# A change to a kernel

A Trainium2 kernel in Tile for eight cores. Each change is traced through the code before it is run; then its result is given, and at the end why.

## The inputs

From the reference program:

~~~python
D_MODEL = 1024
BATCH = 1
SEQ = 4096
DEPTH = 1
HEAD_DIM = 64
MIX_WIDTH = D_MODEL
ATTN_WIDTH = MIX_WIDTH // 2
ATTN_Q_HEADS = ATTN_WIDTH // HEAD_DIM
ATTN_KV_HEADS = 2
KV_WIDTH = ATTN_KV_HEADS * HEAD_DIM
WINDOW = 128
ATTN_BLOCK = 128
RWKV_WIDTH = MIX_WIDTH // 4
RWKV_HEADS = RWKV_WIDTH // HEAD_DIM
DECAY_LORA = 64
ICLR_LORA = 64
RWKV_LN_EPS = 64e-5
GLA_VAL_WIDTH = MIX_WIDTH // 4
GLA_HEADS = 4
GLA_VAL_DIM = GLA_VAL_WIDTH // GLA_HEADS
GLA_KEY_WIDTH = GLA_VAL_WIDTH // 2
GLA_KEY_DIM = GLA_KEY_WIDTH // GLA_HEADS
GLA_GATE_LORA = 16
GLA_GATE_NORMALIZER = 16.0
GLA_CHUNK = 64
IN_SPLITS = (ATTN_WIDTH, KV_WIDTH, KV_WIDTH, ATTN_WIDTH,
             3 * RWKV_WIDTH, RWKV_WIDTH,
             GLA_KEY_WIDTH, GLA_KEY_WIDTH, GLA_VAL_WIDTH, GLA_VAL_WIDTH)
IN_WIDTH = 2 * ATTN_WIDTH + 2 * KV_WIDTH + 4 * RWKV_WIDTH + 2 * GLA_KEY_WIDTH + 2 * GLA_VAL_WIDTH
NORM_EPS = 1e-6
kernel_name = "hybrid_swa_rwkv7_gla_parallel_heads"
~~~

The reference program's inputs, by name, type and shape, before any split over the cores:

~~~text
x: bfloat16 [1, 4096, 1024]
c: bfloat16 [1, 1024]
ada_w: bfloat16 [1, 1024, 3072]
ada_b: bfloat16 [1, 3072]
norm_pre: bfloat16 [1, 1024]
norm_post: bfloat16 [1, 1024]
w_in: bfloat16 [1, 1024, 3072]
w_out: bfloat16 [1, 1024, 1024]
attn_sinks: bfloat16 [1, 8]
rwkv_mu_rkv: bfloat16 [1, 768]
rwkv_mu_w: bfloat16 [1, 1024]
rwkv_mu_a: bfloat16 [1, 1024]
rwkv_w0: bfloat16 [1, 256]
rwkv_w1: bfloat16 [1, 1024, 64]
rwkv_w2: bfloat16 [1, 64, 256]
rwkv_a0: bfloat16 [1, 256]
rwkv_a1: bfloat16 [1, 1024, 64]
rwkv_a2: bfloat16 [1, 64, 256]
rwkv_k_k: bfloat16 [1, 256]
rwkv_k_a: bfloat16 [1, 256]
rwkv_r_k: bfloat16 [1, 4, 64]
rwkv_ln_w: bfloat16 [1, 256]
rwkv_ln_b: bfloat16 [1, 256]
gla_gk1: bfloat16 [1, 1024, 16]
gla_gk2: bfloat16 [1, 16, 128]
gla_gk_b: bfloat16 [1, 128]
gla_norm_w: bfloat16 [1, 64]
~~~

## The kernel

This version passes the check below. Parts that the changes do not touch are left out, as marked.

~~~python
import numpy as np
import ml_dtypes
from concourse import mybir, bass
from concourse.libnrt import (
    PhysicalAddress,
    get_dma_mask_from_physical,
    logical_to_physical_core_id,
)
BF = mybir.dt.bfloat16
F32 = mybir.dt.float32
U16 = mybir.dt.uint16
A = mybir.AluOpType
AF = mybir.ActivationFunctionType
AX = mybir.AxisListType
GROUPS = [list(range(8))]
ALL = ("core_a", "core_b", "hbm")
NP_BF = ml_dtypes.bfloat16
def input_shard_spec():
    return {"ada_w": (None, None, ALL), "ada_b": (None, ALL)}
def _constants():
    t = np.arange(128)
    ident = np.eye(128)
# ... lines 23 to 72 left out
def _per_core():
    tab = np.zeros((8, 128, 12), np.float32)
    for c in range(8):
        tab[c, :, 0] = 1.0 if c > 0 else 0.0
        for j in range(1, 8):
            tab[c, :, j] = 1.0 if j == c else 0.0
    return tab
def kernel(tc, ins, outs, dbg=None):
# ... lines 81 to 92 left out
    V, S, P, PE = nc.vector, nc.scalar, nc.gpsimd, nc.tensor
# ... lines 94 to 98 left out
    ):
        S.preload_act_table_set("natural_log_exp_and_others")
        rot = [0]
        def bank(tag):
            if tag == "pB":
                rot[0] ^= 1
                tag = f"t{rot[0]}"
            return gr.tile([128, 512], F32, name=tag, tag=tag, bufs=2 if tag == "pA" else 1)
        def pair(p):
            if p == 2:
                return bank("t0"), bank("t1")
            if p == 3:
                return bank("pA"), bank("pA")
            return bank(f"w{p}a"), bank(f"w{p}b")
        def after(later, earlier):
            tc.add_manual_dep(later.ins, earlier.ins.name, mybir.DependencyInfo(mybir.DependencyClass.NoSync, mybir.DependencyReason.DATA), reason="table order")
        share = {
            "sga": "DBp", "att": "rrk", "un": "Pst", "sgr": "tha2", "sgg": "MT",
            "gkt": "lmid", "gg_row": "gnz", "gef": "eminus0", "ktok": "eminus1", "sgt": "QT", "jk": "Yl", "GT0": "at0", "GT1": "at1", "Yloc0": "kt0", "Yloc1": "kt1",
        }
        def sb(shape, dt, name, pool=ap):
            return pool.tile(shape, dt, name=name, tag=share.get(name, name))
# ... lines 121 to 125 left out
        def C(name):
            o, n = offs[name]
            return cst[:, o : o + n]
        arena = sb([128, 29696], BF, "arena", wp)
        W = {}
# ... lines 131 to 134 left out
        def win(k, col, n):
            for (lo, hi), t in W.items():
                if lo <= col and col + n <= hi:
                    return t[:, k, col - lo : col - lo + n]
# ... lines 139 to 141 left out
        TK = w_out_f[:, 0:4096].rearrange("p (a i n) -> p a i n", a=2, i=4)
        X = w_out_f[:, 4096:6144].rearrange("p (a i e n) -> p a i e n", a=2, i=4, e=2)
        GS = arena[:, 24576:28672].rearrange("p (a i n) -> p a i n", a=2, i=4)
# ... lines 145 to 183 left out
        def load_w(lo, hi, eng):
            for (a, b), t in W.items():
                if a <= lo and hi <= b:
                    return eng.dma_start(out=t[:, :, lo - a : hi - a], in_=w_src[:, :, lo:hi])
# ... lines 188 to 193 left out
        Z = sb([128, 2, 8, 4, 64], BF, "Z")
# ... lines 195 to 226 left out
        Q = nc.sync
        gate_dma = Q.dma_start(out=gk1[:], in_=ins["gla_gk1"][0].rearrange("(k p) n -> p k n", p=128))
        tc.add_manual_dep(gate_dma.ins, mine_inst.ins.name, mybir.DependencyInfo(mybir.DependencyClass.Sync, mybir.DependencyReason.DATA), reason="weights behind the broadcast")
        def load(*a_, **k_):
            d = Q.dma_start(*a_, **k_)
            after(d, gate_dma)
# ... lines 233 to 258 left out
        def par(nm, j=0):
            o, n = rb[nm]
            return pvb[:, o + j : o + j + 1]
        def parn(nm):
            o, n = rb[nm]
            return pvb[:, o : o + n]
# ... lines 265 to 281 left out
        for lo, hi in ((0, 2), (2, 5)):
# ... lines 283 to 290 left out
            for i in range(lo, hi):
                src = xt[:, i, :] if i < 4 else xh
                V.tensor_scalar_mul(xn[:, i, :], src, rsx[:, i : i + 1])
        tbanks = [bank("pA"), bank("pA"), bank("pB"), bank("pB"), *pair(0), *pair(1)]
        for k in range(8):
            ps = tbanks[k][:, :].bitcast(BF)
# ... lines 297 to 325 left out
        def project(col, n=128, rhs_lo=128, rhs_n=512):
            ps = bank("pA")
            for k in range(8):
                PE.matmul(ps[0:n, 0:rhs_n], win(k, col, n), hT[:, k, rhs_lo : rhs_lo + rhs_n], start=k == 0, stop=k == 7)
            return ps
        lastnle = []
        tanhs = []
        def tanh(o, i_, **kw):
            t = S.activation(o, i_, AF.Tanh, **kw)
            for l_ in lastnle:
                after(t, l_)
            tanhs.append(t)
        def shift_mix(j, o):
            col = 1280 + 128 * j
            ps = project(col)
            hp = bank("w1a")
            for k in range(8):
                PE.matmul(hp[:, 0:1], win(k, col, 128), hT[:, k, 127:128], start=k == 0, stop=k == 7)
            t1 = wk.tile([128, 514], BF, name="t1", tag="t1")
            mu = par("rwkv_mu_rkv", j)
            S.activation(t1[:, 2:514], ps[:], AF.Copy, scale=mu)
            S.activation(t1[:, 1:2], hp[:, 0:1], AF.Copy, scale=mu)
            V.scalar_tensor_tensor(o, ps[:], omu[:, j : j + 1], t1[:, 1:513], A.mult, A.add)
            return o
        rrk = sb([128, 4, 512], BF, "rrk")
# ... lines 351 to 359 left out
        def key(p):
# ... lines 361 to 363 left out
            sq = wk.tile([128, 512], BF, name="sq", tag="bA", bufs=3)
            P.tensor_tensor(sq[:], kraw[p], kraw[p], A.mult)
            ps = bank("w1b")
            PE.matmul(ps[:], blk2[:, p, :], sq[:], start=True, stop=True)
            ssk = wk.tile([128, 512], F32, name="ssk", tag="fA")
# ... lines 369 to 371 left out
            rn = wk.tile([128, 512], F32, name="rn", tag="fB")
# ... lines 373 to 378 left out
        key(0)
        ps = bank("pA")
        for k in range(8):
            PE.matmul(ps[:], lora_m[:, k, :], hT[:, k, 128:640], start=k == 0, stop=False)
# ... lines 383 to 390 left out
        rr, vv, rt, at, bt, kt, bonus = [], [], [], [], [], [], []
        def project_rv(p):
            rv.append((shift_mix(0 + p, rrk[:, p, :]), shift_mix(4 + p, sb([128, 512], BF, f"vv{p}")[:])))
        rv = []
        lws = []
        for p in range(2):
            ps = bank("pB")
            PE.matmul(ps[:], w2a[:, 0, 128 * p : 128 * p + 128], lmid[:], start=True, stop=True)
            lw = wk.tile([128, 512], F32, name="lw", tag="fA")
# ... lines 400 to 408 left out
        def prepare(p):
            lw = lws[p]
            bcum = wk.tile([128, 512], F32, name="bcum", tag="fB")
# ... lines 412 to 419 left out
            def chunks(ap_):
                return ap_.rearrange("p (c t) -> p c t", t=64)
# ... lines 422 to 429 left out
            am = wk.tile([128, 512], BF, name="am", tag="bB", bufs=3)
# ... lines 431 to 434 left out
            km = wk.tile([128, 512], BF, name="km", tag="bC", bufs=3)
# ... lines 436 to 439 left out
            rkk = wk.tile([128, 512], BF, name="rkk", tag="rkk")
# ... lines 441 to 448 left out
        def add_bonus(p, rkk):
            ps = bank("pA")
            PE.matmul(ps[:], hblk[:, p, :], rkk[:], start=True, stop=True)
            bo = sb([128, 512], BF, f"bonus{p}")
            V.tensor_mul(bo[:], ps[:], vv[p])
            bonus.append(bo)
        QT = sb([128, 2, 8, 64], BF, "QT")
        MT = sb([128, 2, 8, 128], BF, "MT")
        P.memset(MT[:], 0.0)
        Yl = sb([128, 2, 8, 64], BF, "Yl")
        def chunk_phase(p):
# ... lines 460 to 467 left out
            UA = wk.tile([128, 4, 2, 2, 64], BF, name="UA", tag=f"UA{p}", bufs=1)
            Tt = wk.tile([128, 4, 2, 64], BF, name="Tt", tag=f"Tt{p}", bufs=1)
            AkV = wk.tile([128, 4, 2, 64], BF, name="AkV", tag=f"AkV{p}", bufs=1)
            def tview(t):
                return t[:].rearrange("p (i e t) -> p i e t", i=4, e=2)
# ... lines 473 to 520 left out
            for c in range(2):
                qm, dy = (b_[:].rearrange("p (i n) -> p i n", i=4) for b_ in pair(p))
                sl = slice(64 * c, 64 * c + 64)
                for i in range(4):
                    for e in range(2):
                        es = slice(64 * e, 64 * e + 64)
                        W_ = X[sl, p, i, e, 0:64]
# ... lines 528 to 553 left out
        P.memset(Zq, 0.0)
        ps = bank("pA")
        for k in range(8):
            PE.matmul(ps[0:16, :], gk1[:, k, :], hT[:, k, 128:640], start=k == 0, stop=k == 7)
        gkm = xall_f[0:16, 3072:3584]
        S.copy(gkm, ps[0:16, :])
        ps = bank("pA")
        PE.matmul(ps[:], gk2[:], gkm, start=True, stop=True)
        gnz = sb([128, 512], F32, "gnz")
        V.tensor_scalar(gnz[:], ps[:], -1.0, ngkb[:], A.mult, A.add)
        gab = wk.tile([128, 512], F32, name="gab", tag="fA")
# ... lines 565 to 572 left out
        gb4 = gb[:].rearrange("p (i t) -> p i t", t=128)
        gd = wk.tile([128, 512], F32, name="gd", tag="fB")[:].rearrange("p (i t) -> p i t", t=128)
        V.tensor_tensor(gd, gb4, gb4[:, :, 63:64].to_broadcast([128, 4, 128]), A.subtract)
        V.tensor_scalar(gd, gd, 80.0, -80.0, A.min, A.max)
        gep = wk.tile([128, 512], BF, name="gep", tag="t1")
        gem = wk.tile([128, 512], BF, name="gem", tag="t1")
        gef = sb([128, 512], BF, "gef")
        gdd = sb([128, 6], F32, "gdd")
        V.tensor_copy(gdd[:, 0:1], gb4[:, 0, 63:64])
        V.tensor_tensor(gdd[:, 1:4], gb4[:, 1:4, 63], gb4[:, 0:3, 63], A.subtract)
        V.tensor_tensor(gdd[:, 4:5], gb4[:, 3, 127:128], gb4[:, 3, 63:64], A.subtract)
        V.tensor_copy(gdd[:, 5:6], gb4[:, 3, 127:128])
        gde = sb([128, 6], F32, "gde")
        gexp = [S.activation(gde[:], gdd[:], AF.Exp)]
        gexp.append(S.activation(gep[:], gd.rearrange("p i t -> p (i t)"), AF.Exp))
        gexp.append(S.activation(gem[:], gd.rearrange("p i t -> p (i t)"), AF.Exp, scale=-1.0))
        gexp.append(S.activation(gef[:], gb[:], AF.Exp))
        q_aug = xt[:].rearrange("p i d -> p (i d)").rearrange("p (h t) -> p h t", h=8)[0:69]
        nc.sync.dma_start(out=q_aug[64:69, :, :], in_=qal_d[:, :, :])
        idt = arena[:, 24576:25472].rearrange("p (j n) -> p j n", j=7)
        for j in range(7):
            P.tensor_scalar_mul(idt[:, j, :], C("ident"), tab[:, j + 1 : j + 2])
        for lo, n in ((0, 128), (128, 512)):
            ps = project(512, 128, lo, n)
            for g in range(2):
                S.copy(k_aug[0:64, g, lo : lo + n], ps[64 * g : 64 * g + 64, 0:n])
        def q_proj(g):
            ps = project(128 * g)
            for e in range(2):
                S.activation(q_aug[0:64, 2 * g + e, :], ps[64 * e : 64 * e + 64, :], AF.Copy, scale=0.125)
        q_proj(0)
        q_proj(1)
        Va = sb([128, 5, 128], BF, "Va")
        for i in range(5):
            ps = bank("pA")
            for k in range(8):
                PE.matmul(ps[:, 0:128], hT[:, k, 128 * i : 128 * i + 128], win(k, 640, 128), start=k == 0, stop=k == 7)
            S.copy(Va[:, i, :], ps[:, 0:128])
        dV = sb([128, 4, 128], BF, "dV")
        V.tensor_tensor(dV[:], Va[:, 1:5, :], Va[:, 0:4, :], A.subtract)
        q_proj(2)
        q_proj(3)
        sinks = sb([128, 8], F32, "sinks")
        sk = sb([128, 8], BF, "sk")
        V.memset(sk[:], 0.0)
        o, _ = rb["sinks"]
        V.tensor_copy(sk[0:8, :], C("ident")[0:8, 0:8])
        V.tensor_tensor(sk[0:8, :], sk[0:8, :], pvb[0:8, o : o + 1].to_broadcast([8, 8]), A.mult)
        ps = bank("pA")
        PE.matmul(ps[:, 0:8], ones_c[:], sk[:], start=True, stop=True)
        V.tensor_copy(sinks[:], ps[:, 0:8])
        nsinks = sb([128, 8], F32, "nsinks")
        V.tensor_scalar_mul(nsinks[:], sinks[:], -1.0)
        for p in range(2):
            add_bonus(p, rkks[p])
        xr_ = sb([128, 384], BF, "xchg_r")
        xchg = [xr_[:, 0:192], xr_[:, 192:384]]
        xchg_g = sb([128, 66], BF, "xchg_g")
        def scan(p, tag):
            V.tensor_copy(Pst[:, p, 0, 0:64], C("ident2"))
            for ch in range(8):
                ps = tag()
                PE.matmul(ps[:, 0:128], MT[:, p, ch, :], Pst[:, p, ch, :], start=True, stop=True)
                V.scalar_tensor_tensor(Pst[:, p, ch + 1, :], ps[:, 0:128], Dall[:, p, ch : ch + 1], DBp[:, p, ch, :], A.mult, A.add)
            for e in range(2):
                es = slice(64 * e, 64 * e + 64)
                V.tensor_copy(Mbd[es, p, es], Pst[es, p, 8, 0:64])
            ps = tag()
            PE.matmul(ps[:, 0:128], Mbd[:, p, :], C("ident"), start=True, stop=True)
            V.tensor_copy(xchg[p][:, 0:128], ps[:, 0:128])
            V.tensor_copy(xchg[p][:, 128:192], Pst[:, p, 8, 64:128])
        scan(0, lambda: bank("t0"))
        scan(1, lambda: bank("t1"))
        GT, Yloc = [], []
        for p in range(2):
            gp, yp = pair(2)
            for ch in range(8):
                for e in range(2):
                    es = slice(64 * e, 64 * e + 64)
                    cs = slice(64 * ch, 64 * ch + 64)
                    PE.matmul(gp[es, cs], Pst[es, p, ch, 0:64], QT[es, p, ch, :], start=True, stop=True)
                    PE.matmul(yp[es, cs], Pst[es, p, ch, 64:128], QT[es, p, ch, :], start=True, stop=True)
            g_ = sb([128, 512], BF, f"GT{p}")
            S.copy(g_[:], gp[:])
            y_ = sb([128, 512], BF, f"Yloc{p}")
            V.tensor_tensor(y_[:], yp[:], Yl[:, p, :, :].rearrange("p c t -> p (c t)"), A.add)
            GT.append(g_)
            Yloc.append(y_)
        un = sb([128, 4, 512], BF, "un")
        xa_r = xall_f[:, 0:3072].rearrange("p (r f) -> p r f", r=8)
        xa = [xa_r[:, :, 0:192], xa_r[:, :, 192:384]]
        xa_g = xall_f[:, 3072:3600].rearrange("p (r f) -> p r f", r=8)
        def exchange(dst, src):
            with tc.collective(replica_groups=GROUPS, shared_outs=[dst], sems=1) as cc:
                inc = cc.remote_dma_broadcast_einops(dst, src[:], remote_sem=cc.sems[0], repeat="R p f -> S p R f")
                cc.wait_inc(cc.sems[0], inc, acquire=[dst])
        exchange(xa_r, xr_)
        att = sb([128, 4, 512], BF, "att")
        exps = []
        table = [reload]
        def texp(*a_, **k_):
            t = S.activation(*a_, **k_)
            after(t, table[0])
            exps.append(t)
        def attend(i, g, cur, prv):
            for h4 in range(4):
                lq = q_aug[:, 4 * g + h4, 128 * i : 128 * i + 128]
                hs_ = slice(128 * h4, 128 * h4 + 128)
                PE.matmul(prv[:, hs_], lq, k_aug[:, g, 128 * i : 128 * i + 128], start=True, stop=True)
                PE.matmul(cur[:, hs_], lq, k_aug[:, g, 128 * i + 128 : 128 * i + 256], start=True, stop=True)
            V.copy_predicated(cur[:].rearrange("p (h t) -> p h t", h=4), prevm[:].unsqueeze(1).to_broadcast([128, 4, 128]), prv[:].rearrange("p (h t) -> p h t", h=4))
            nm = wk.tile([128, 4], F32, name="nm", tag="nm", bufs=4)
            V.tensor_reduce(nm[:], cur[:].rearrange("p (h t) -> p h t", h=4), AX.X, A.max)
            skg = sinks[:, 4 * g : 4 * g + 4]
            V.scalar_tensor_tensor(nm[:], nm[:], -1.0, nsinks[:, 4 * g : 4 * g + 4], A.mult, A.min)
            es_ = wk.tile([128, 4], F32, name="es", tag="es", bufs=4)
            V.tensor_tensor(es_[:], skg, nm[:], A.add)
            texp(es_[:], es_[:], AF.Exp)
            rs = wk.tile([128, 4], F32, name="rs", tag="rs", bufs=4)
            Pm = wk.tile([128, 512], BF, name="Pm", tag="bA", bufs=3)[:].rearrange("p (h t) -> p h t", h=4)
            for h4 in range(4):
                hs_ = slice(128 * h4, 128 * h4 + 128)
                texp(Pm[:, h4, :], cur[:, hs_], AF.Exp, bias=nm[:, h4 : h4 + 1], accum_out=rs[:, h4 : h4 + 1])
            def rest():
                V.tensor_tensor(rs[:], rs[:], es_[:], A.add)
                V.reciprocal(rs[:], rs[:])
                dg = wk.tile([128, 512], BF, name="dg", tag="bC", bufs=3)[:].rearrange("p (h t) -> p h t", h=4)
                pt = cur
                for h4 in range(4):
                    hs_ = slice(128 * h4, 128 * h4 + 128)
                    V.tensor_scalar_mul(dg[:, h4, :], C("ident"), rs[:, h4 : h4 + 1])
                    PE.matmul(pt[:, hs_], Pm[:, h4, :], dg[:, h4, :], start=True, stop=True)
                PT = wk.tile([128, 4, 128], BF, name="PT", tag="PT")
                S.copy(PT[:].rearrange("p h t -> p (h t)"), pt[:])
                PTc = wk.tile([128, 512], BF, name="PTc", tag="bB", bufs=3)[:].rearrange("p (h t) -> p h t", h=4)
                V.tensor_tensor(PTc, PT[:], C("causal_t").unsqueeze(1).to_broadcast([128, 4, 128]), A.mult)
                op = cur
                for e in range(2):
                    o = op[64 * e : 64 * e + 64, 0:256]
                    PE.matmul(o, Va[:, i, 64 * g : 64 * g + 64], PT[:, e::2, :], start=True, stop=False)
                    PE.matmul(o, dV[:, i, 64 * g : 64 * g + 64], PTc[:, e::2, :], start=False, stop=True)
                S.copy(att[:, 2 * g : 2 * g + 2, 128 * i : 128 * i + 128], op[:, 0:256].rearrange("p (u t) -> p u t", u=2))
            return rest
        epsr = sb([128, 1], F32, "epsr")
        V.memset(epsr[:], 64e-5)
        epsg = sb([128, 1], F32, "epsg")
        V.memset(epsg[:], 1e-5)
        Hall = arena[:, 27520:28416].rearrange("p (j n) -> p j n", j=7)
        def fold_rwkv():
            ps = bank("t1")
            V.tensor_copy(Hall[:, 0, :].rearrange("p (u n) -> p u n", u=2), xa_r[:, 0, :].rearrange("p (u n) -> p u n", u=2)[:, :, 128:192])
            for j in range(1, 7):
                for p in range(2):
                    o = ps[:, 256 * p + 64 * (j % 4) : 256 * p + 64 * (j % 4) + 64]
                    PE.matmul(o, xa[p][:, j, 0:128], Hall[:, j - 1, 64 * p : 64 * p + 64], start=True, stop=True)
                    V.tensor_tensor(Hall[:, j, 64 * p : 64 * p + 64], o, xa[p][:, j, 128:192], A.add)
            ps = bank("t1")
            for j in range(7):
                PE.matmul(ps[:, 0:128], idt[:, j, :], Hall[:, j, :], start=j == 0, stop=j == 6)
            for e in range(2):
                es = slice(64 * e, 64 * e + 64)
                V.tensor_copy(SinBD[es, :, es], ps[es, 0:128].rearrange("p (u n) -> p u n", u=2))
        def head_norm(m, h, yb, mb):
            yp, mp = bank(yb), bank(mb)
            cols = slice(256 * h, 256 * h + 256)
            for u in range(2):
                o = yp[:, 256 * u : 256 * u + 256]
                if m == 0:
                    PE.matmul(o, SinBD[:, u, :], GT[u][:, cols], start=True, stop=False)
                    PE.matmul(o, C("ident"), Yloc[u][:, cols], start=False, stop=True)
                else:
                    PE.matmul(o, SgBD[:, 128 * u : 128 * u + 128], qg[:, cols], start=True, stop=False)
                    PE.matmul(o, C("ident"), Gloc[:, u, cols], start=False, stop=True)
            yr = wk.tile([128, 1024], BF, name="yr", tag=f"UA{m}", bufs=1)
            ysq, ri = yr[:, 0:512], yr[:, 512:1024]
            S.activation(ysq, yp[:], AF.Square)
            PE.matmul(mp[:], C("mean_blk"), ysq, start=True, stop=True)
            lr = wk.tile([128, 512], F32, name="lr", tag="fB")
            texp(lr[:], mp[:], AF.Ln, bias=epsg[:] if m else epsr[:])
            texp(ri, lr[:], AF.Exp, scale=-0.5)
            if m:
                V.scalar_tensor_tensor(un[:, 2:4, cols], yp[:].rearrange("p (u n) -> p u n", u=2), hln[:, 4:5], ri.rearrange("p (u n) -> p u n", u=2), A.mult, A.mult)
            else:
                for u in range(2):
                    us = slice(256 * u, 256 * u + 256)
                    V.scalar_tensor_tensor(un[:, u, cols], yp[:, us], hln[:, u : u + 1], ri[:, us], A.mult, A.mult)
                    V.scalar_tensor_tensor(un[:, u, cols], un[:, u, cols], hln[:, 2 + u : 3 + u], bonus[u][:, cols], A.add, A.add)
        ps = project(2304)
        gq = sb([128, 512], BF, "gq")
        S.activation(gq[:], ps[:], AF.Copy, scale=float(32.0**-0.5))
        ps_k = project(2432)
        gkt = sb([128, 512], BF, "gkt")
        S.copy(gkt[:], ps_k[:])
        Vg = sb([128, 4, 256], BF, "Vg")
        for i in range(4):
            ps = bank("pA")
            for k in range(8):
                PE.matmul(ps[:, 0:256], hT[:, k, 128 + 128 * i : 256 + 128 * i], win(k, 2560, 256), start=k == 0, stop=k == 7)
            S.copy(Vg[:, i, :], ps[:, 0:256])
        pv00 = attend(0, 0, bank("w0a"), bank("w1b"))
        pv00()
        pv01 = attend(0, 1, bank("w0b"), bank("w1b"))
        pv01()
        pv10 = attend(1, 0, bank("w1a"), bank("w1b"))
        pv10()
        pv11 = attend(1, 1, bank("w0a"), bank("w1b"))
        pv11()
        V.tensor_mul(gkt[:], gkt[:], gem[:])
        for h in range(4):
            hs_ = slice(32 * h, 32 * h + 32)
            eng = V if h % 2 == 0 else P
            eng.tensor_mul(Zq[hs_, :, h, :], gq[hs_, :].rearrange("p (i t) -> p i t", t=128), gep[hs_, :].rearrange("p (i t) -> p i t", t=128))
        qg = sb([128, 512], BF, "qg")
        V.tensor_mul(qg[:], gq[:], gef[:])
        ktok = sb([128, 4, 128], BF, "ktok")
        ps_t = bank("pB")
        for i in range(4):
            tok = slice(128 * i, 128 * i + 128)
            PE.matmul(ps_t[:, tok], gkt[:, tok], C("ident"), start=True, stop=True)
        S.copy(ktok[:].rearrange("p i t -> p (i t)"), ps_t[:])
        for i in range(4):
            tok = slice(128 * i, 128 * i + 128)
            ps = bank("pB")
            PE.matmul(ps[:], gkt[:, tok], Zq[:, i, :, :].rearrange("p h t -> p (h t)"), start=True, stop=True)
            graw = wk.tile([128, 512], BF, name="graw", tag=("Tt0", "AkV0", "Tt1", "AkV1")[i], bufs=1)
            S.copy(graw[:], ps[:])
            P.tensor_tensor(Gat[:, i, :].rearrange("p (h t) -> p h t", h=4), graw[:].rearrange("p (h t) -> p h t", h=4), C("causal_t").unsqueeze(1).to_broadcast([128, 4, 128]), A.mult)
        Rst = sb([128, 5, 64], BF, "Rst")
        Rf = sb([128, 64], F32, "Rf")
        for i in range(4):
            ps = bank("pB")
            for h in range(4):
                PE.matmul(ps[32 * h : 32 * h + 32, 0:64], ktok[:, i, 32 * h : 32 * h + 32], Vg[:, i, 64 * h : 64 * h + 64], start=True, stop=True, tile_position=(0, 32 * h))
            nxt = gde[:, i + 1 : i + 2]
            if i == 0:
                V.tensor_scalar_mul(Rf[:], ps[:, 0:64], nxt)
            else:
                V.tensor_tensor(Rf[:], ps[:, 0:64], Rf[:], A.add)
                V.tensor_scalar_mul(Rf[:], Rf[:], nxt)
            V.tensor_copy(Rst[:, i + 1, :], Rf[:])
        V.tensor_copy(xchg_g[:, 0:64], Rf[:])
        V.tensor_copy(xchg_g[:, 64:65], gde[:, 5:6])
        V.memset(xchg_g[:, 65:66], 0.0)
        Gloc = arena[:, 28672:29696].rearrange("p (u n) -> p u n", u=2)
        for u in range(2):
            ps = bank("pB")
            for i in range(4):
                for e in range(2):
                    h = 2 * u + e
                    o = ps[64 * e : 64 * e + 64, 128 * i : 128 * i + 128]
                    PE.matmul(o, Vg[:, i, 64 * h : 64 * h + 64], Gat[:, i, 128 * h : 128 * h + 128], start=True, stop=i == 0)
                    if i > 0:
                        PE.matmul(o, Rst[:, i, :], Zq[:, i, h, :], start=False, stop=True)
            S.copy(Gloc[:, u, :], ps[:])
        exchange(xa_g, xchg_g)
        nc.sync.dma_start(out=w_out[:], in_=ins["w_out"][0].rearrange("(k p) n -> p k n", p=128))
        xr = Z[:].rearrange("p a c z t -> p (a c z t)").rearrange("p (i d) -> p i d", i=4)
        nc.sync.dma_start(out=xr, in_=x[0, bass.ds(pid * 512, 512), :].rearrange("(i p) d -> p i d", p=128))
        ot = xr
        sga = sb([128, 4, 512], BF, "sga")
        sgr = sb([128, 2, 512], BF, "sgr")
        sgg = sb([128, 2, 512], BF, "sgg")
        ng = [0]
        sgt = sb([128, 2, 512], BF, "sgt")
        def gate(col, dst, u, h):
            ps = bank("pA")
            for v in range(2):
                for k in range(8):
                    PE.matmul(ps[:, 256 * v : 256 * v + 256], win(k, col + 128 * v, 128), hT[:, k, 128 + 256 * h : 384 + 256 * h], start=k == 0, stop=k == 7)
            ng[0] ^= 1
            e_ = arena[:, 25472 + 1024 * ng[0] : 26496 + 1024 * ng[0]].bitcast(F32)
            S.activation(e_, ps[:], AF.Exp, scale=-1.0)
            sg = sgt[:, ng[0], :].rearrange("p (v n) -> p v n", v=2)
            S.activation(e_, e_, AF.Ln, bias=1.0)
            S.activation(sgt[:, ng[0], :], e_, AF.Exp, scale=-1.0)
            o = dst[:, u : u + 2, 256 * h : 256 * h + 256]
            V.tensor_copy(o, ps[:].rearrange("p (v n) -> p v n", v=2))
            V.tensor_tensor(o, o, sg, A.mult)
        Sg = sb([128, 64], F32, "Sg")
        Sga = sb([128, 64], F32, "Sga")
        gDr = sb([128, 8], F32, "gDr")
        def fold_gla():
            gm = arena[:, 6144:7040].bitcast(F32).rearrange("p (n j) -> p n j", j=7)
            gsc = arena[:, 7040:7936].bitcast(F32).rearrange("p (n j) -> p n j", j=7)
            pass
            P.tensor_copy(gDr[:, 0:7], xa_g[:, 0:7, 64])
            P.memset(gDr[:, 0:1], 0.0)
            P.tensor_copy(gm, xa_g[:, 0:7, 0:64].rearrange("p j n -> p n j"))
            gdb = arena[:, 7936:8832].bitcast(F32).rearrange("p (n j) -> p n j", j=7)
            P.tensor_copy(gdb, gDr[:, 0:7].unsqueeze(1).to_broadcast([128, 64, 7]))
            V.tensor_tensor_scan(gsc.rearrange("p n j -> p (n j)"), gdb.rearrange("p n j -> p (n j)"), gm.rearrange("p n j -> p (n j)"), 0.0, A.mult, A.add)
            V.tensor_tensor(gsc, gsc, tab[:, 1:8].unsqueeze(1).to_broadcast([128, 64, 7]), A.mult)
            V.tensor_reduce(Sga[:], gsc, AX.X, A.add)
            for h in range(4):
                hs_ = slice(32 * h, 32 * h + 32)
                P.tensor_copy(SgBD[hs_, 64 * h : 64 * h + 64], Sga[hs_, :])
        jk = sb([128, 512], BF, "jk")
        def apply_gates(i):
            cols = slice(128 * i, 128 * i + 128)
            for t, dst in ((sga, att[:, :, cols]), (sgr, un[:, 0:2, cols]), (sgg, un[:, 2:4, cols])):
                V.tensor_mul(dst, dst, t[:, :, cols])
        def finish(i, pr):
            banks = pair(pr)
            tok = slice(128 * i, 128 * i + 128)
            yps = []
            s2 = wk.tile([128, 2], F32, name="s2", tag="s2")
            def proj(hf, ks):
                for k in ks:
                    PE.matmul(banks[hf][:], att[:, k, tok] if k < 4 else un[:, k - 4, tok], w_out[:, k, 512 * hf : 512 * hf + 512], start=k == 0, stop=k == 7)
            if i < 2:
                for ks in (range(4), range(4, 6), range(6, 8)):
                    proj(0, ks)
                    proj(1, ks)
            for hf in range(2):
                ps = banks[hf]
                if i >= 2:
                    proj(hf, range(8))
                S.activation(jk[:], ps[:], AF.Square, accum_out=s2[:, hf : hf + 1])
                o1 = wk.tile([128, 512], BF, name="o1", tag="o1", bufs=2)
                V.tensor_tensor(o1[:], ps[:], gg_row[:, 512 * hf : 512 * hf + 512], A.mult)
                yps.append(o1)
            s1 = wk.tile([128, 1], F32, name="s1", tag="s1")
            V.tensor_tensor(s1[:], s2[:, 0:1], s2[:, 1:2], A.add)
            texp(s1[:], s1[:], AF.Ln, scale=1.0 / 1024, bias=eps6[:])
            texp(s1[:], s1[:], AF.Exp, scale=-0.5)
            for hf in range(2):
                fs = slice(512 * hf, 512 * hf + 512)
                V.scalar_tensor_tensor(ot[:, i, fs], yps[hf][:], s1[:], xr[:, i, fs], A.mult, A.add)
        fold_rwkv()
        gate(2048, sgr, 0, 0)
        fold_gla()
        gate(768, sga, 0, 0)
        gate(1024, sga, 2, 0)
        gate(2816, sgg, 0, 0)
        head_norm(0, 0, "t0", "pA")
        gate(2048, sgr, 0, 1)
        gate(768, sga, 0, 1)
        gate(1024, sga, 2, 1)
        gate(2816, sgg, 0, 1)
        gg = sb([128, 8], F32, "gg")
        V.tensor_mul(gg[:], ada[:, 16:24], parn("norm_post"))
        gg_hi = sb([128, 8], BF, "gg_hi")
        gg_lo = sb([128, 8], BF, "gg_lo")
        V.tensor_copy(gg_hi[:], gg[:])
        V.tensor_sub(gg_lo[:], gg[:], gg_hi[:])
        gg_row = sb([128, 1024], BF, "gg_row")
        for hf in range(2):
            ps = bank("pA")
            for k in range(4):
                kk = 4 * hf + k
                PE.matmul(ps[:, 128 * k : 128 * k + 128], gg_hi[:, kk : kk + 1].to_broadcast([128, 128]), C("ident"), start=True, stop=False)
                PE.matmul(ps[:, 128 * k : 128 * k + 128], gg_lo[:, kk : kk + 1].to_broadcast([128, 128]), C("ident"), start=False, stop=True)
            S.copy(gg_row[:, 512 * hf : 512 * hf + 512], ps[:])
        head_norm(1, 0, "t1", "pA")
        apply_gates(0)
        finish(0, 0)
        pv20 = attend(2, 0, bank("w0b"), bank("w1b"))
        pv20()
        apply_gates(1)
        finish(1, 1)
        pv21 = attend(2, 1, bank("w1a"), bank("w1b"))
        pv21()
        pv30 = attend(3, 0, bank("w1a"), bank("w1b"))
        pv30()
        pv31 = attend(3, 1, bank("w0b"), bank("w1b"))
        pv31()
        head_norm(0, 1, "t0", "pA")
        head_norm(1, 1, "t1", "pA")
        apply_gates(2)
        finish(2, 3)
        apply_gates(3)
        finish(3, 2)
        tc.no_sync_barrier()
        parts = ((0, 0, 512), (0, 512, 1024), (1, 0, 1024), (2, 0, 1024), (3, 0, 512), (3, 512, 1024))
        recv = [arena[:, 7168 * i : 7168 * i + 7168].rearrange("p (r d) -> p r d", r=7) for i in range(4)]
        out_v = out[0].rearrange("(r i p) d -> i p r d", r=8, p=128)
        with tc.collective(replica_groups=GROUPS, shared_outs=recv, sems=len(parts)) as cc:
            for arm in tc.SwitchCoreId([mybir.EngineType.Pool], n=256):
                r = arm.logical % 8
                base = arm.logical - r
                dst = logical_to_physical_core_id(base, arm.node_id_4)
                to = PhysicalAddress.from_phys(dst)
                def mask(q):
                    return get_dma_mask_from_physical(logical_to_physical_core_id(base + q, arm.node_id_4), dst)
                if r:
                    for q, (i, lo, hi) in enumerate(parts):
                        cc.remote_dma(recv[i][:, r - 1, lo:hi], ot[:, i, lo:hi], remote_sem=cc.sems[q], pid=to.pnc, routing_id=arm.pa.rid, dma_engine_mask=mask(r))
                else:
                    cc.wait_entry_barrier(synchronizes=recv)
                    n = sum(bin(mask(q)).count("1") for q in range(1, 8))
                    for q, (i, lo, hi) in enumerate(parts):
                        cc.wait_inc(cc.sems[q], n, acquire=[recv[i][:, :, lo:hi]])
            for i, lo, hi in parts:
                nc.sync.dma_start(out=out_v[i][:, 0, lo:hi], in_=ot[:, i, lo:hi], cond=(pid == 0), cond_hint=True)
                nc.sync.dma_start(out=out_v[i][:, 1:8, lo:hi], in_=recv[i][:, :, lo:hi], cond=(pid == 0), cond_hint=True)
~~~

## The check

Each version is built for the chip and then run in the instruction-level simulator with its race detector on. The run must end, and the outputs must be finite and agree with the reference within bounds. A version can fail by a data race, a semaphore race, a deadlock, NaN or inf, wrong values, a read of memory that it has not written, or a refusal by the build. The simulator fills memory that was never written with NaN and refuses most reads of bytes that still belong to an earlier tile. Tile gives a tile its slot at its first write; tiles of one tag take their slots in the order in which the code first writes them, while other ready work may be reordered; a deadlock over slots is found when the kernel is built. The race detector takes semaphore waits and drains, with what follows from them, as order. Queue order serves between TensorE's matmuls and transposes, except in the row-tile case below; on another engine it does not order a compute instruction's write after an earlier compute instruction's read, whatever the distance. It also counts as data races, when nothing orders them, two engines on one PSUM bank and 32-partition quadrant, reads included; two matmuls from different row tiles of one tiling mode into one bank and quadrant; and two Pool instructions in which different Q7 cores both read or both write the same 16 partitions, the cores being counted from each operand's start partition. A wait on an engine's compute instruction covers its earlier compute instructions. Most reads of SBUF or PSUM bytes last written under another tensor's name are refused, padding included.

## Change 1, to the kernel above

~~~diff
--- before.py
+++ after.py
@@ -773,10 +773,6 @@
         pv00()
         pv01 = attend(0, 1, bank("w0b"), bank("w1b"))
         pv01()
-        pv10 = attend(1, 0, bank("w1a"), bank("w1b"))
-        pv10()
-        pv11 = attend(1, 1, bank("w0a"), bank("w1b"))
-        pv11()
         V.tensor_mul(gkt[:], gkt[:], gem[:])
         for h in range(4):
             hs_ = slice(32 * h, 32 * h + 32)
@@ -825,6 +821,10 @@
                         PE.matmul(o, Rst[:, i, :], Zq[:, i, h, :], start=False, stop=True)
             S.copy(Gloc[:, u, :], ps[:])
         exchange(xa_g, xchg_g)
+        pv10 = attend(1, 0, bank("w1a"), bank("w1b"))
+        pv10()
+        pv11 = attend(1, 1, bank("w0a"), bank("w1b"))
+        pv11()
         nc.sync.dma_start(out=w_out[:], in_=ins["w_out"][0].rearrange("(k p) n -> p k n", p=128))
         xr = Z[:].rearrange("p a c z t -> p (a c z t)").rearrange("p (i d) -> p i d", i=4)
         nc.sync.dma_start(out=xr, in_=x[0, bass.ds(pid * 512, 512), :].rearrange("(i p) d -> p i d", p=128))
@@ -899,14 +899,15 @@
                 fs = slice(512 * hf, 512 * hf + 512)
                 V.scalar_tensor_tensor(ot[:, i, fs], yps[hf][:], s1[:], xr[:, i, fs], A.mult, A.add)
         fold_rwkv()
-        gate(2048, sgr, 0, 0)
         fold_gla()
         gate(768, sga, 0, 0)
         gate(1024, sga, 2, 0)
         gate(2816, sgg, 0, 0)
-        head_norm(0, 0, "t0", "pA")
         gate(2048, sgr, 0, 1)
         gate(768, sga, 0, 1)
+        gate(2048, sgr, 0, 0)
+        pv20 = attend(2, 0, bank("w0b"), bank("w1b"))
+        pv20()
         gate(1024, sga, 2, 1)
         gate(2816, sgg, 0, 1)
         gg = sb([128, 8], F32, "gg")
@@ -923,18 +924,17 @@
                 PE.matmul(ps[:, 128 * k : 128 * k + 128], gg_hi[:, kk : kk + 1].to_broadcast([128, 128]), C("ident"), start=True, stop=False)
                 PE.matmul(ps[:, 128 * k : 128 * k + 128], gg_lo[:, kk : kk + 1].to_broadcast([128, 128]), C("ident"), start=False, stop=True)
             S.copy(gg_row[:, 512 * hf : 512 * hf + 512], ps[:])
+        head_norm(0, 0, "t0", "pA")
         head_norm(1, 0, "t1", "pA")
-        apply_gates(0)
-        finish(0, 0)
-        pv20 = attend(2, 0, bank("w0b"), bank("w1b"))
-        pv20()
-        apply_gates(1)
-        finish(1, 1)
         pv21 = attend(2, 1, bank("w1a"), bank("w1b"))
         pv21()
         pv30 = attend(3, 0, bank("w1a"), bank("w1b"))
+        apply_gates(0)
+        finish(0, 3)
+        pv31 = attend(3, 1, bank("w0b"), bank("w1b"))
+        apply_gates(1)
+        finish(1, 2)
         pv30()
-        pv31 = attend(3, 1, bank("w0b"), bank("w1b"))
         pv31()
         head_norm(0, 1, "t0", "pA")
         head_norm(1, 1, "t1", "pA")
~~~

### Trace

1. Hunks in the diff's order.
- Hunk 1 removes `attend(1,0)` (w1a, w1b) and `attend(1,1)` (w0a, w1b) from before the `gkt` multiply.
- Hunk 2 puts both after `exchange(xa_g, xchg_g)`, before the `w_out` DMA.
- Hunk 3 moves `gate(2048, sgr, 0, 0)` behind `fold_gla()` and six other gates' worth of code, removes `head_norm(0, 0, ...)` there, and inserts `attend(2,0)` (w0b, w1b).
- Hunk 4 puts `head_norm(0,0)` (t0, pA) after `gg_row`. `finish(0, 0)` becomes `finish(0, 3)` (pA, pA), and `finish(1, 1)` becomes `finish(1, 2)` (t0, t1). `pv30()` is delayed past both finishes and past `attend(3,1)`.

2. Hunk 2 operands: are they intact at the later place? `attend(1, g)` reads `q_aug`, `k_aug`, `Va`, `dV`, `sinks`, `nsinks`, `prevm` and the constants `ident` and `causal_t`. In the printed stretch jumped over, the writes go to `gkt`, `Zq`, `qg`, `ktok`, `graw`, `Gat`, `Rst`, `Rf`, `xchg_g`, `Gloc` (arena 28672:29696) and `xa_g`. None names an operand of `attend`. The definition of `k_aug` is not printed, but `attend(3, 1)` reads the same tiles later still. It writes `att[:, 2g:2g+2, 128:256]`, whose first printed reader is `apply_gates(1)`, still later. Closed.

3. Does `gate(2048, sgr, 0, 0)` read overwritten weights? `fold_gla` writes arena columns 6144:8832 as scratch, and `win` may return arena views. The old code already ran `gate(2048, sgr, 0, 1)` after `fold_gla`, with the same `col`, the same v = 0, 1 and all eight k. Those weight bytes are therefore identical and live after the scratch writes. The halves differ only in `hT` columns, 128:384 against 384:640, and `hT` is not written here. Closed by the equal weight slices.

4. Gate scratch. `ng[0] ^= 1` gives 1, 0, 1, ... over eight calls, so `e_` is 26496:27520 then 25472:26496. Neither meets `idt` (24576:25472) nor `Hall` (27520:28416). Reuse two gates later is a dependency inside one tile, which Tile orders.

5. Are all gate halves written before use? h = 0: sga u 0 and 2, sgg, sgr, all before `apply_gates(0)`. h = 1: sgr, sga 0, sga 2, sgg, all before `apply_gates(2)`. `un[:, 0:2, 0:256]` comes from `head_norm(0,0)` and `un[:, 2:4, 0:256]` from `head_norm(1,0)`; both precede `apply_gates(0)`. `gg_row` precedes both finishes. Closed.

6. `head_norm(0,0)` later: does a shared tag break? `un` shares `Pst`, whose last printed reads are the GT/Yloc matmuls. `yr` uses UA0, with the second `head_norm(0, 1)` still later. The t0 order is GT/pB rotation, `head_norm(0,0)`, `finish(1)`, `head_norm(0,1)`, `finish(3)`. For t1: `head_norm(1,0)`, `finish(1)`, `head_norm(1,1)`, `finish(3)`. Each finishes its accesses before the next first write.

7. Does `finish(0, 3)` deadlock on pA? pA has two slots. Before it, `mp` of `head_norm(1,0)` ends at its `Ln`. The finish takes both slots, with `proj(0, ks)` and `proj(1, ks)` alternating over 4, 2, 2 values of k. Neither `attend(3,1)` nor `finish(1, 2)` asks for pA; the next pA is in `head_norm(0,1)`, after both squares and `o1` products. Closed.

8. Interleaved accumulation: does one group's start clear the other's bits? The Trainium skill's PSUM page says a first matmul clears the bits of its own 2 KiB bank. `banks[0]` and `banks[1]` are separate 512-fp32 tiles, one bank each. Closed.

9. Delayed `pv30()`. Held across: w1a as `cur`, one `es`, one `rs`, one bA `Pm`. `attend(3,1)` adds w0b, second `es` and `rs` of four, second bA of three. w1b is freed by the first `copy_predicated`. The finishes need `s1`, `s2`, two `o1`, `jk` and pA or t0/t1. `pv30()` then takes bC, PT, bB, and `pv31()` repeats. w1a and w0b have no printed request after those. Program order thus always frees a slot before the next tile of its tag needs it.

10. In-place `att`: `apply_gates(1)` touches 128:256, while `pv30` and `pv31` write 384:512 before `apply_gates(3)`. `pv20`, `pv21` precede `apply_gates(2)`. Closed.

11. Race side: `attend` has no Pool instruction, so Pool neighbours gain nothing. Its score matmuls use 69 rows from partition 0, the rest 128 rows, so no new pair of row tiles shares a bank. Different engines on one bank share a tile, which Tile serializes. Activations stay Exp, Ln, Copy, Square, and `texp` still follows `table[0]`.

12. Weighing: the riskiest new holding is w1a and its `Pm` across two finishes; step 9 closes it with `bufs=3` for bA and finishes on pA and t0/t1. The riskiest moved read is the gate behind `fold_gla`, closed in step 3. No fault was found; the unseen buffer counts leave a small remainder. The forecast is that it passes.

Verdict before the run: it passes the check (chance of passing: 91 in 100).

### Result

The version passed the check.

## Why change 1 passed

A near version deadlocked:

~~~text
concourse.bass_interp.DeadlockException: Deadlock detected!
Tile w1a_2600 (needed by I-2603, InstMatmult from kernel.py::682) is waiting for a slot of tag 'w1a' (without tag= or offset=, a tile's tag is its name) of pool 'gr' (bufs=1); all of that tag's slots are held by w1a_2550.
Tile w1b_2658 (needed by I-2659, InstMatmult from kernel.py::681) is waiting for a slot of tag 'w1b' (without tag= or offset=, a tile's tag is its name) of pool 'gr' (bufs=1); all of that tag's slots are held by w1b_2601.
If the tiles on a line above must be live at the same time, raise bufs= for their tag or give some of them another tag.
[cut]
~~~

From that version to this one:

~~~diff
--- before.py
+++ after.py
@@ -771,7 +771,7 @@
             S.copy(Vg[:, i, :], ps[:, 0:256])
         pv00 = attend(0, 0, bank("w0a"), bank("w1b"))
+        pv00()
         pv01 = attend(0, 1, bank("w0b"), bank("w1b"))
         pv01()
-        pv00()
         V.tensor_mul(gkt[:], gkt[:], gem[:])
         for h in range(4):
@@ -901,5 +901,4 @@
         fold_rwkv()
         fold_gla()
-        gate(2048, sgr, 0, 0)
         gate(768, sga, 0, 0)
         gate(1024, sga, 2, 0)
@@ -907,11 +906,9 @@
         gate(2048, sgr, 0, 1)
         gate(768, sga, 0, 1)
+        gate(2048, sgr, 0, 0)
         pv20 = attend(2, 0, bank("w0b"), bank("w1b"))
         pv20()
         gate(1024, sga, 2, 1)
         gate(2816, sgg, 0, 1)
-        head_norm(0, 0, "t0", "pA")
-        head_norm(1, 0, "t1", "pA")
-        pv21 = attend(2, 1, bank("w1a"), bank("w1b"))
         gg = sb([128, 8], F32, "gg")
         V.tensor_mul(gg[:], ada[:, 16:24], parn("norm_post"))
@@ -928,4 +925,8 @@
                 PE.matmul(ps[:, 128 * k : 128 * k + 128], gg_lo[:, kk : kk + 1].to_broadcast([128, 128]), C("ident"), start=False, stop=True)
             S.copy(gg_row[:, 512 * hf : 512 * hf + 512], ps[:])
+        head_norm(0, 0, "t0", "pA")
+        head_norm(1, 0, "t1", "pA")
+        pv21 = attend(2, 1, bank("w1a"), bank("w1b"))
+        pv21()
         pv30 = attend(3, 0, bank("w1a"), bank("w1b"))
         apply_gates(0)
@@ -938,5 +939,4 @@
         head_norm(0, 1, "t0", "pA")
         head_norm(1, 1, "t1", "pA")
-        pv21()
         apply_gates(2)
         finish(2, 3)
~~~

The place most easily broken is tag `w1a`, `bufs=1`, in the last attention blocks. `pv21 = attend(2, 1, bank("w1a"), bank("w1b"))` keeps `cur` until the final `S.copy(att[...], op[...])` inside `rest()`, and `pv30 = attend(3, 0, bank("w1a"), bank("w1b"))` needs that slot next. Here `pv21()` stands directly between them. `pv30()` may wait past both finishes because they use pA, t0 and t1, and `attend(3, 1)` uses w0b; w1b is free again after `copy_predicated`.

The near version wrote `pv21()` after `pv30()`, `pv31()` and two `head_norm` calls. Its message fits: `w1a_2600`, by its place the tile of `attend(3, 0)`, waits for `w1a_2550`, that of `attend(2, 1)`. `w1b_2658` waits for `w1b_2601`, likely because the `copy_predicated` of `attend(3, 0)` lacks its `cur`.

`pv21()` could likely not run early: its `dg` and `PT` share tags with those of `pv30()`, written earlier in the code, and tiles of one tag are first written in code order. The rule is from the check's text and the message: a one-slot tile must have its last use before a later tile of the tag can take the slot, so that last use must not itself wait for the later tile or for work behind it. The build found the cycle, so no program reached a chip.

The trace in hindsight. Step 9 decided it: it followed the banks and work tiles held by the delayed `pv30()` and found the later requests on other tags, or on tags with slots to spare (`es`, `rs`, `bA`). It did not quote the handover of w1a from `pv21()` to `attend(3, 0)`, the point where the near version failed; its general sentence on program order covers it.

Step 1 is false in "six other gates' worth of code": five gates precede the moved one (768, 1024, 2816 at h = 0; 2048, 768 at h = 1). Step 6 leaves the two t1 banks of `fold_rwkv` out of its list; they come earlier and change nothing.

Steps 2 and 9 rest in part on unprinted definitions (`k_aug`, the pools' default buffer counts). The pass settles those doubts for the build and simulator.

To carry over. When a deferred closure still uses a PSUM tile of a one-slot tag, check that its call comes before the next request for that tag, and that its own tiles do not queue behind tiles of the block that is waiting.
